# A change to a kernel

A Trainium2 kernel in raw Bass. Each change is traced through the code before it is run; then its result is given, and at the end why.

## The inputs

From the reference program:

~~~python
D_MODEL = 1024
BATCH = 1
SEQ = 256
DEPTH = 1
CHUNK = 64
M_HEADS = 4
M_HEAD_DIM = D_MODEL // M_HEADS
M_WIDTH = M_HEADS * M_HEAD_DIM
CONV_K = 4
SGU_BLOCK = 128
SGU_GROUPS = 4
SGU_WIDTH = D_MODEL
SGU_GROUP_DIM = SGU_WIDTH // SGU_GROUPS
D_FF = 2816
PROJ_SIZES = (M_WIDTH, M_WIDTH, M_WIDTH, M_WIDTH, M_HEADS, M_HEADS, 2 * SGU_WIDTH, D_MODEL, D_MODEL)
N_PROJ = 4 * M_WIDTH + 2 * M_HEADS + 2 * SGU_WIDTH + 2 * D_MODEL
RMS_EPS = 1e-6
LN_EPS = 1e-5
DEPTH_2 = 2
N_EVEN = (DEPTH_2 + 1) // 2
N_ODD = DEPTH_2 // 2
N_SUB = 3
FFN_RES = 0.5
D_FF_2 = ((8 * D_MODEL // 3 + 127) // 128) * 128
POOL_WINDOWS = (2, 4, 8, 16)
POOL_GROUPS = len(POOL_WINDOWS)
POOL_DIM = D_MODEL // 2
POOL_GROUP_DIM = POOL_DIM // POOL_GROUPS
D_SSM = D_MODEL
SSD_HEADDIM = 64
SSD_HEADS = D_SSM // SSD_HEADDIM
SSD_GROUPS = 2
D_STATE = 128
CONV_DIM = D_SSM + 2 * SSD_GROUPS * D_STATE
SSD_CHUNK = 128
IN_AB = POOL_DIM + D_SSM + CONV_DIM + SSD_HEADS
OUT_AB = POOL_DIM + D_SSM
def setup_inputs(seed=0):
    out = dict(first_inputs(seed))
    for name, value in second_inputs(seed + 1).items():
        if name != "x":
            out[name + "_2"] = value
    return out
def setup_inputs(seed=0):
    import zlib
    import numpy as np
    out = dict(_drawn_inputs(seed))
    spreads = {}
    factors = {'mlstm_conv_b': 8.0,
     'mlstm_b_igate': 8.0,
     'mlstm_head_norm_g': 4.352,
     'sgu_norm_g': 4.095,
     'sgu_norm_b': 8.0,
     'ffn2_norm_g': 3.075,
     'pool_scale_2': 7.122,
     'ssd_conv_b_2': 8.0,
     'ssd_d_2': 8.0,
     'ssd_norm_g_2': 4.354,
     'mla_q_norm_g_2': 8.0,
     'mla_kv_norm_g_2': 8.0}
    for name, (base, spread) in spreads.items():
        noise = np.random.default_rng([zlib.crc32(name.encode()), seed]).standard_normal(out[name].shape)
        drawn = base * np.exp(spread * noise) if base else spread * noise
        out[name] = __import__('jax').numpy.asarray(drawn.astype(out[name].dtype))
    for name, factor in factors.items():
        out[name] = (out[name] * factor).astype(out[name].dtype)
    return out
~~~

## The kernel

This version passes the check below. Parts that the changes do not touch are left out, as marked.

~~~python
import numpy as np
import concourse.bass as bass
from concourse import mybir
from contextlib import ExitStack
P = 128
T = 256
W = T + 2
D = 1024
KD = D // P
DFF = 2816
STEPS = DFF // 256
BLK = 2048
# ... lines 13 to 46 left out
def build_program(nc, a_x, a_pos, a_stream, a_mod, a_params, a_consts, a_sgu, a_out, phases=PHASES):
# ... lines 48 to 58 left out
    with ExitStack() as ctx:
# ... lines 60 to 62 left out
        def sem(name):
            if name not in sems:
                sems[name] = ctx.enter_context(nc.semaphore(name))
            return sems[name]
# ... lines 67 to 102 left out
        bank = [ctx.enter_context(nc.psum_tensor(f"bank{i}", [P, 512], F32)) for i in range(8)]
# ... lines 104 to 273 left out
        def act_norm(act, n, split=True, shift=None):
# ... lines 275 to 294 left out
            if split:
                for k in range(KD):
                    act.wait_ge(sem("xn_ready"), ready_before[n] + k + 1)
# ... lines 298 to 354 left out
        def dve_norm(dve, n, g, shift=None, split=True):
# ... lines 356 to 371 left out
            for k in range(KD):
                ins = dve.scalar_tensor_tensor(out=dst[:, k, :], in0=x[:, k, :], scalar=g[:, k:k + 1],
                                               in1=STAT[:, 0:T], op0=ALU.mult, op1=ALU.mult)
                if split:
                    ins.then_inc(sem("xn_ready"), 1)
# ... lines 377 to 421 left out
        def dve_first_remainders(dve):
# ... lines 423 to 428 left out
            for k in range(4, 8):
                dve.tensor_scalar(xh[:, k, :], x[:, k, :], g[:, k:k + 1], None, ALU.mult).then_inc(sem("xn_ready"), 1)
# ... lines 431 to 433 left out
            for k in range(4, 8):
                dve.wait_ge(sem("xn_ready"), k - 3)
# ... lines 436 to 484 left out
        ready_before, b0 = {}, 0
        for n in split_index:
            ready_before[n] = b0
# ... lines 488 to 551 left out
        def pe_first_block(pe, out):
            s = slot_of(0)
            for part, (w, xs) in enumerate(((whi, xh), (whi, xl), (wlo, xh))):
                if part == 2:
                    pe.wait_ge(sem("w_lo_ready"), 1)
                for k in range(KD):
# ... lines 558 to 562 left out
                    if part == 0:
                        pe.wait_ge(sem("xn_rounded" if k < 4 else "xn_ready"), 2 * k + 2 if k < 4 else k - 3)
# ... lines 565 to 828 left out
                dve.tensor_tensor(mod_tab[:, c0:c1], MODP[:, 0:8 * groups], prm("mod_b")[:, c0:c1], ALU.add)\
                   .then_inc(sem("mod_stored"), 1)
            post(F0 + 1, S0, 0)
            def turn(i, with_mod, last):
                    g0 = group0[f]
                    for q in range(2):
                        b = F0 + 2 + 3 * q
                        if with_mod:
                            mod_block(2 * q, g0, i)
                        dve_split(dve, b + 2, i, 6)
                        if with_mod:
                            mod_block(2 * q + 1, g0, i)
                        dve_split(dve, b + 3, i, 6)
                        post(b + 1, S0 + 1 + q, (1 + q) % 2, i, 6, 2)
                        if not (last and q == 1):
                            dve_split(dve, b + 4, i, 6)
                        if with_mod and q == 1:
                            mod_sum(g0, i)
            more = F0 + 33 < N_BLOCKS
            if groups:
                with dve.Fori(0, groups) as i:
                    turn(i, True, False)
            if groups < 5:
                with dve.Fori(groups, 4 + more) as i:
                    turn(i, False, False)
            if not more:
                turn(4, False, True)
            dve_phase_residual(dve, n)
            if groups:
                mod_store()
                dve.wait_ge(sem("mod_stored"), 1 + sum(MOD_GROUPS[e] > 0 for e in range(f)))
        group0, g = {}, 0
        for f in range(6):
            group0[f] = g
            g += MOD_GROUPS[f]
        MIX_ACC = (STAT, MODP, GATE, UP)
        def over(ap, shape):
            return ap.unsqueeze(1).to_broadcast(shape)
        def row_pick(n_rows, r):
            return ident[0:n_rows, r:r + 1].to_broadcast([n_rows, P])
        def act_conv(act, name, src, dst, w, b, t0):
            for m in range(2):
                act.activation(dst[:, m, :], src[:, m, :], ACT.Identity, scale=w[:, 4 * (t0 + m) + 3:4 * (t0 + m) + 4],
                               bias=b[:, t0 + m:t0 + m + 1]).then_inc(sem(name + "_start"), 1)
        def dve_conv(dve, name, src, dst, w, t0, done):
            step = 0
            for s in range(1, 4):
                for m in range(2):
                    wcol = w[:, 4 * (t0 + m) + 3 - s:4 * (t0 + m) + 4 - s]
                    if s == 1 and m == 0:
                        dve.wait_ge(sem(name + "_start"), t0 + 2)
                    elif s > 1:
                        dve.wait_ge(sem(name), done + step - 1)
                    dve.scalar_tensor_tensor(out=dst[:, m, s:T], in0=src[:, m, 0:T - s], scalar=wcol,
                                             in1=dst[:, m, s:T], op0=ALU.mult, op1=ALU.add).then_inc(sem(name), 1)
                    step += 1
        def dve_row_parts(dve, name, src, n, width=T):
            step = sem(name)
            for i, p0 in enumerate((0, 32, 64)):
                part, rest = row_parts[p0:p0 + n, 0:width], src if i == 0 else std[p0:p0 + n, 0:width]
                dve.tensor_copy(part, rest).then_inc(step, 1)
                if i < 2:
                    dve.wait_ge(step, 2 * i + 1)
                    dve.tensor_tensor(std[p0 + 32:p0 + 32 + n, 0:width], rest, part, ALU.subtract).then_inc(step, 1)
                    dve.wait_ge(step, 2 * i + 2)
        def pe_row(pe, out, h, c0, c1, start):
            return pe.matmul(out, row_of3[:, h:h + 1].to_broadcast([96, P]), row_parts[:, c0:c1], start=start, stop=True,
                             skip_group_check=True)
        def pe_mask(pe, out, which):
            lhsT, rhs = (ident_b, mask_b) if which == "maskT" else (mask_b, ident_b)
            return pe.matmul(out, lhsT[:, :], rhs[:, :], start=False, stop=True, skip_group_check=True)
        (qk, v_tok, fo, gsu, sgu_v, pre, e1, p1) = region(
            m1_qk=([P, 16, T], F32), m1_v=([P, 2, D], F32), m1_fo=([P, KD, T], F32), m1_gsu=([P, KD, T], F32),
            m1_sgu_v=([P, 2, D], F32), m1_pre=([P, 2, 2, T], F32), m1_e=([P, 2, 384], F32), m1_p=([P, 2, 384], F32))
        sgu_gb = gsu
        _, merged_hi, _, merged_lo = region(
            m1_over_q=([P, KD, T], F32), m1_merged_hi=([P, KD, T], F32R), m1_over_v=([P, 2, D], F32),
            m1_merged_lo=([P, KD, T], F32R))
        (_, _, yh, yl) = region(m1_y_q=([P, 16, T], F32), m1_y_v=([P, 2, D], F32), m1_yh=([P, KD, T], F32R),
                                m1_yl=([P, KD, T], F32R))
# ... lines 909 to 915 stand in the diff
                if j < 6:
                    pe.wait_ge(sem("m1_evac"), j - 3)
                elif j < 14:
                    pe.wait_ge(sem("m1_conv"), 6 * (j - 5))
                else:
                    pe.wait_ge(sem("m1_evac"), j - 9)
                out = pair((GATE, UP)[j % 2])
                (pe_tok if 12 <= j < 16 else pe_in)(pe, F0 + j, out, **kw)
            def column_sums():
                pe.wait_ge(sem("x_paired"), N_PAIRS * pair_index[n] + N_PAIRS)
                for tt in range(2):
                    mm = pe.matmul(STAT[:, T + tt:T + tt + 1], xm[:, 0, tt * P:tt * P + P], cols[:, 68:69],
                                   start=(tt == 0), stop=True, skip_group_check=True)
                mm.then_inc(sem("x_summed"), 1)
            def spread_factor():
                pe.wait_ge(sem("rstd_ready"), norm_index[n] + 1)
                for tt in range(2):
                    mm = pe.matmul(STAT[:, tt * P:tt * P + P], rstd[:, tt:tt + 1].to_broadcast([P, P]), ident,
                                   start=(tt == 0), stop=True, skip_group_check=True)
                mm.then_inc(sem("rstd_spread"), 1)
            def values():
                for j in range(4):
                    pe_tok(pe, F0 + j, V_OUT[j], xs=(yh, yl), first_pass_waits=rounded_before[n] if j == 0 else None,
                           between=spread_factor if j == 2 else None)
                    if j == 1:
# ... lines 941 to 946 stand in the diff
                mm.then_inc(sem("rows_ready"), 1)
            def ccols():
                pe.wait_ge(sem("m1_row"), 13)
                for tt in range(2):
                    mm = pe.matmul(STAT[:, 4 * tt:4 * tt + 4], rows[0:4, 0, tt * P:tt * P + P], ident[0:4, 0:4],
                                   start=True, stop=True)
                mm.then_inc(sem("m1_ccols"), 1)
            def head_a(h):
                if h >= 1:
                    pe.wait_ge(sem("m1_p"), h)
                else:
                    pe.wait_ge(sem("m1_silu"), 8)
                for st in range(2):
                    for k in range(2):
                        mm = pe.matmul(ACC[0][:, 256 * st:256 * st + T - P * st], qk[:, 8 + 2 * h + k, st * P:st * P + P],
                                       qk[:, 2 * h + k, st * P:T], start=(st == 0 and k == 0), stop=(k == 1),
                                       skip_group_check=True)
                mm.then_inc(sem("m1_scores"), 1)
                if h >= 1:
                    pe.wait_ge(sem("m1_e_ready"), 2 * h)
                if h == 0:
                    pe.wait_ge(sem("m1_row_parts"), 5)
                pe_row(pe, ACC[1][:, 0:T], h, 0, T, True)
                pe_row(pe, ACC[1][:, 256:384], h, P, T, False)
                pe_mask(pe, ACC[1][:, 0:P], "maskT")
                pe_mask(pe, ACC[1][:, 256:384], "maskT").then_inc(sem("m1_bias"), 1)
            def head_b(h):
                if h >= 1:
                    pe.wait_ge(sem("m1_h"), h)
                pe.wait_ge(sem("m1_p"), h + 1)
                p = p1[:, h % 2, :]
                pe.matmul(ACC[3][:, 0:T], ones, p[:, 0:T], start=True, stop=False, skip_group_check=True)
                pe.matmul(ACC[3][:, P:T], ones, p[:, 256:384], start=False, stop=True, skip_group_check=True)
                pe.matmul(ACC[3][:, T:2 * T], row_pick(4, h), rows[0:4, 3, :], start=False, stop=True,
                          skip_group_check=True).then_inc(sem("m1_den"), 1)
                for e in range(2):
                    c = h * DH_M + e * P
                    pe.matmul(ACC[2][:, e * T:e * T + T], v_tok[:, 0, c:c + P], p[:, 0:T], start=(e == 0), stop=False,
                              skip_group_check=True)
                    mm = pe.matmul(ACC[2][:, e * T + P:e * T + T], v_tok[:, 1, c:c + P], p[:, 256:384], start=False,
                                   stop=True, skip_group_check=True)
                mm.then_inc(sem("m1_num"), 1)
            def means():
                pe.wait_ge(sem("m1_p"), 4)
                pe.wait_ge(sem("m1_e_ready"), 8)
                for h in range(HEADS_M):
                    pe.wait_ge(sem("m1_h_paired"), h + 1)
                    pe.matmul(pair(ACC[h // 2])[:, h % 2, :], ones, xm[:, 4 + h, :], start=True, stop=True)\
                      .then_inc(sem("m1_mean"), 1)
            def variances():
                for h in range(HEADS_M):
                    pe.wait_ge(sem("m1_squares_paired"), h + 1)
                    for tt in range(2):
                        c = 2 * h + tt
                        mm = pe.matmul(ACC[2][:, c:c + 1], xm[:, 2 * h, tt * P:tt * P + P], ones[:, 0:1],
                                       start=(h == 0 and tt == 0), stop=True, skip_group_check=True)
                mm.then_inc(sem("m1_var"), 1)
            def spread():
                pe.wait_ge(sem("m1_inv"), 1)
                for h in range(HEADS_M):
                    for tt in range(2):
                        c = 2 * h + tt
                        mm = pe.matmul(pair(ACC[2 + h // 2])[:, h % 2, tt * P:tt * P + P],
                                       cols[:, 32 + c:33 + c].to_broadcast([P, P]), ident,
                                       start=(h % 2 == 0 and tt == 0), stop=True, skip_group_check=True)
                    if h % 2 == 1:
                        mm.then_inc(sem("m1_spread"), 1)
            def sgu():
                pe.wait_ge(sem("m1_centred"), 4)
                pe.wait_ge(sem("m1_normed"), 4)
                pe.wait_ge(sem("m1_sgu_ready"), 2)
                pe.wait_ge(sem("m1_bias_parts"), 5)
                for c in range(KD):
                    for nb in range(2):
                        out = pair(ACC[c // 2])[:, c % 2, nb * P:nb * P + P]
                        pe.matmul(out, sgu_v[:, nb, c * P:c * P + P], prm("sgu_wT")[:, (c // 2) * P:(c // 2) * P + P],
                                  start=True, stop=False, skip_group_check=True)
                        mm = pe_row(pe, out, c // 2, 0, P, False)
                    if c % 2 == 1:
# ... lines 1026 to 1034 stand in the diff
                    ccols()
                if j in HEAD_A:
                    head_a(HEAD_A[j])
                if j in HEAD_B:
                    head_b(HEAD_B[j])
                if j == MEAN_AFTER:
                    means()
                if j == VAR_AFTER:
                    variances()
                if j == SPREAD_AFTER:
                    spread()
                if j == SGU_AFTER:
                    sgu()
            for b in range(MIX1_OUT):
                pe.wait_ge(sem("m1_split"), b + 1)
                pe_out(pe, F0 + MIX1_IN + b, merged_hi[:, 2 * b:2 * b + 2, :], merged_lo[:, 2 * b:2 * b + 2, :], b == 0,
                       b == MIX1_OUT - 1, acc=MIX_ACC, banks_free=("m1_evac", 24) if b == 0 else None)
        def act_mix1(act, n, _):
            F0 = first_block[n]
            ni, g = norm_index[n], prm(GAIN_OF[n])
            act.activation(std[:, 8:9], cols[:, 64:65], ACT.Sqrt)
            for b, (k0, k1) in enumerate(X_TILES):
                act.wait_ge(sem("x_updated"), X_STEPS * (last_stage(n) + 1) - X_STEPS + b + 1)
                for k in range(k0, k1):
                    act.activation(yh[:, k, :], x[:, k, :], ACT.Identity, scale=g[:, k:k + 1]).then_inc(sem("xn_rounded"), 1)
            act_split(act, F0 + 2)
            for half in range(2):
                act_squares(act, half)
            act_split(act, F0 + 3)
            act.wait_ge(sem("x_summed"), ni + 1)
            act.activation(std[:, 0:2], STAT[:, T:T + 2], ACT.Sqrt, bias=cols[:, 64:65]).then_inc(sem("std_ready"), 1)
            act_split(act, F0 + 4)
            def value(j):
                act.wait_ge(sem("w_used"), F0 + j + 1)
                for tt in range(2):
                    ins = act.activation(v_tok[:, tt, 256 * j:256 * j + 256], V_OUT[j][:, tt, :], ACT.Identity,
                                         scale=rstd[:, tt:tt + 1])
                ins.then_inc(sem("m1_evac"), 1)
            act.wait_ge(sem("rstd_ready"), ni + 1)
            value(0)
            value(1)
            for k in range(KD):
                act.wait_ge(sem("xn_ready"), ready_before[n] + k + 1)
                act.activation(xh[:, k, :], xm[:, k, :], ACT.Copy).then_inc(sem("xn_rounded"), 1)
            act_split(act, F0 + 5)
            value(2)
            act_split(act, F0 + 6)
            value(3)
            act.dma_start(sgu_gb[:, :, :], a_sgu.rearrange("p (k t) -> p k t", k=KD)).then_inc(sem("sgu_loaded"), 16)
            r = rows
            def row_chain():
                act.wait_ge(sem("rows_ready"), 1)
                act.wait_ge(sem("m1_masked"), 1)
                for row, p0, bias in ((0, 0, prm("b_i")), (1, 32, prm("b_f"))):
                    act.activation(r[0:4, row, 0:P], MODP[p0:p0 + 4, 0:P], ACT.Identity, bias=bias[p0:p0 + 4, :])
                    act.activation(r[0:4, row, P:T], MODP[64 + p0:68 + p0, P:T], ACT.Identity,
                                   bias=cols[64 + p0:68 + p0, 70:71]).then_inc(sem("m1_row"), 1)
                act.wait_ge(sem("m1_row"), 2)
                act.activation(r[0:4, 2, :], r[0:4, 1, :], ACT.Abs).then_inc(sem("m1_row"), 1)
                act.wait_ge(sem("m1_row"), 3)
                act.activation(r[0:4, 2, :], r[0:4, 2, :], ACT.Exp, scale=-1.0).then_inc(sem("m1_row"), 1)
                act.wait_ge(sem("m1_row"), 4)
                act.activation(r[0:4, 2, :], r[0:4, 2, :], ACT.Ln, bias=cst("ones")[0:4, 0:1]).then_inc(sem("m1_row"), 1)
            def row_end():
                act.wait_ge(sem("m1_row"), 12)
                act.activation(r[0:4, 3, :], r[0:4, 3, :], ACT.Exp, scale=-1.0).then_inc(sem("m1_row"), 1)
            def head_a(h):
                if h == 0:
                    act.wait_ge(sem("m1_cols"), 1)
                if h >= 2:
                    act.wait_ge(sem("m1_p"), h - 1)
                act.wait_ge(sem("m1_bias"), h + 1)
                for st in range(2):
                    c0, c1 = 256 * st, 256 * st + T - P * st
                    act.activation(e1[:, h % 2, c0:c1], ACC[1][:, c0:c1], ACT.Exp,
                                   bias=cols[:, 4 * st + h:4 * st + h + 1]).then_inc(sem("m1_e_ready"), 1)
            def head_b(h):
                act.wait_ge(sem("m1_den"), h + 1)
                if h >= 1:
                    act.wait_ge(sem("m1_h"), h)
                act.activation(std[:, :], ACC[3][:, 0:T], ACT.Abs).then_inc(sem("m1_abs"), 1)
            def blk(j):
                if j >= 5:
                    act_split(act, F0 + j + 2)
                bank_j = pair((GATE, UP)[j % 2])
                if j < 12:
                    i = j - 4
                    act.wait_ge(sem("w_used"), F0 + j + 1)
                    if i >= 2:
                        act.wait_ge(sem("m1_silu"), i - 1)
                    act_conv(act, "m1_conv", bank_j, pre[:, i % 2], prm("conv_w1"), prm("conv_b1"), 2 * i)
                if 5 <= j < 13:
                    i = j - 5
                    act.wait_ge(sem("m1_conv"), 6 * i + 6)
                    act.activation(qk[:, 2 * i:2 * i + 2, :], pre[:, i % 2], ACT.Silu).then_inc(sem("m1_silu"), 1)
                if j < 12:
                    return
                act.wait_ge(sem("w_used"), F0 + j + 1)
                c = (j % 4) * 256
                if j < 16:
                    act.activation(sgu_v[:, :, c:c + 256], bank_j, ACT.Gelu).then_inc(sem("m1_evac"), 1)
                else:
                    if j == 16:
                        for tt in range(2):
                            act.wait_ge(sem("m1_sgu_var"), tt + 1)
                            act.activation(cols[:, 20 + tt:21 + tt], cols[:, 17 + 2 * tt:18 + 2 * tt], ACT.Sqrt,
                                           bias=cols[:, 65:66]).then_inc(sem("m1_sgu_std"), 1)
                    k = 2 * (j % 4)
                    if j < 20:
                        dst, f = fo[:, k:k + 2, :], ACT.Sigmoid
                    elif j < 24:
                        dst, f = pre[:, j % 2], ACT.Sigmoid
                    elif j < 28:
                        dst, f = gsu[:, k:k + 2, :], ACT.Sigmoid
                    else:
                        dst, f = pre[:, j % 2], ACT.Gelu
                    if j == 24:
                        act.wait_ge(sem("m1_sgu_ready"), 2)
                    if 22 <= j < 24:
                        act.wait_ge(sem("m1_gated"), j - 21)
                    if j >= 28:
                        act.wait_ge(sem("m1_gated"), 4 + max(0, j - 29))
                    act.activation(dst, bank_j, f).then_inc(sem("m1_evac"), 1)
            def round_merged(b):
                act.wait_ge(sem("m1_merged"), b + 1)
# ... lines 1160 to 1169 stand in the diff
                if j in HEAD_B:
                    head_b(HEAD_B[j])
                if j == MEAN_AFTER:
                    for h in range(HEADS_M):
                        act.wait_ge(sem("m1_centred"), h + 1)
                        act.activation(xm[:, 2 * h:2 * h + 2, :], qk[:, 2 * h:2 * h + 2, :], ACT.Square)\
                           .then_inc(sem("m1_squared"), 1)
                if j == VAR_AFTER:
                    act.wait_ge(sem("m1_var"), 1)
                    act.activation(cols[:, 24:32], ACC[2][:, 0:8], ACT.Sqrt, scale=1.0 / DH_M, bias=cols[:, 65:66])\
                       .then_inc(sem("m1_std"), 1)
                if j >= 29:
                    round_merged(j - 29)
            round_merged(3)
            for b in range(3):
                act_split(act, F0 + MIX1_IN + 2 + b)
            act_split_halves(act, next_stage(n))
        def dve_mix1(dve, n, _):
            F0 = first_block[n]
            ni, g = norm_index[n], prm(GAIN_OF[n])
            for k in range(KD):
                dve.wait_ge(sem("xn_rounded"), rounded_before[n] + k + 1)
                dve.scalar_tensor_tensor(out=yl[:, k, :], in0=x[:, k, :], scalar=g[:, k:k + 1], in1=yh[:, k, :].bitcast(F32),
                                         op0=ALU.mult, op1=ALU.subtract).then_inc(sem("xn_split"), 1)
                if k == 3:
                    dve_split_half(dve, n, 2)
            dve_split(dve, F0 + 2)
            dve_fold_squares(dve, n)
            dve_split(dve, F0 + 3)
            dve.wait_ge(sem("std_ready"), ni + 1)
            dve.reciprocal(rstd[:, 0:2], std[:, 0:2]).then_inc(sem("rstd_ready"), 1)
            dve_split(dve, F0 + 4)
            dve.wait_ge(sem("rstd_spread"), spread_index[n] + 1)
            for k in range(KD):
                dve.scalar_tensor_tensor(out=xm[:, k, :], in0=x[:, k, :], scalar=g[:, k:k + 1], in1=STAT[:, 0:T],
                                         op0=ALU.mult, op1=ALU.mult).then_inc(sem("xn_ready"), 1)
            for k in range(KD):
                dve.wait_ge(sem("xn_rounded"), rounded_before[n] + KD + k + 1)
                dve.tensor_tensor(xl[:, k, :], xm[:, k, :], xh[:, k, :].bitcast(F32), ALU.subtract).then_inc(sem("xn_split"), 1)
            dve_split(dve, F0 + 5)
            wt = prm("sgu_wT").rearrange("p (g t) -> p g t", g=SGU_G)
            dve.tensor_copy(cols[64:68, 70:71], prm("b_i")[0:4, :])
            dve.tensor_copy(cols[96:100, 70:71], prm("b_f")[32:36, :])
            dve.memset(wt[64:128, :, 0:64], 0.0).then_inc(sem("m1_masked"), 1)
            def row_chain():
                r = rows
                dve.wait_ge(sem("m1_row"), 5)
                dve.tensor_scalar(r[0:4, 3, :], r[0:4, 1, :], 0.0, None, ALU.min).then_inc(sem("m1_row"), 1)
                dve.wait_ge(sem("m1_row"), 6)
                dve.tensor_tensor(r[0:4, 3, :], r[0:4, 3, :], r[0:4, 2, :], ALU.subtract).then_inc(sem("m1_row"), 1)
                dve.wait_ge(sem("m1_row"), 7)
                dve.tensor_tensor_scan(r[0:4, 4, :], ones[0:4, 0:1].to_broadcast([4, T]), r[0:4, 3, :], 0.0,
                                       ALU.mult, ALU.add).then_inc(sem("m1_row"), 1)
                dve.wait_ge(sem("m1_row"), 8)
                dve.tensor_tensor(r[0:4, 0, :], r[0:4, 0, :], r[0:4, 4, :], ALU.subtract).then_inc(sem("m1_row"), 1)
                dve.wait_ge(sem("m1_row"), 9)
                dve.tensor_tensor_scan(r[0:4, 1, :], r[0:4, 0, :], r[0:4, 0, :], 0.0, ALU.max, ALU.max)\
                   .then_inc(sem("m1_row"), 1)
                dve.wait_ge(sem("m1_row"), 10)
                dve.tensor_tensor(r[0:4, 3, :], r[0:4, 4, :], r[0:4, 1, :], ALU.add).then_inc(sem("m1_row"), 1)
                dve.tensor_scalar(r[0:4, 2, :], r[0:4, 1, :], -1.0, None, ALU.mult).then_inc(sem("m1_row"), 1)
            def head_a(h):
                dve.wait_ge(sem("m1_scores"), h + 1)
                dve.wait_ge(sem("m1_e_ready"), 2 * h + 2)
                if h >= 2:
                    dve.wait_ge(sem("m1_num"), h - 1)
                dve.scalar_tensor_tensor(out=p1[:, h % 2, :], in0=ACC[0][:, 0:384], scalar=DH_M ** -0.5,
                                         in1=e1[:, h % 2, :], op0=ALU.mult, op1=ALU.mult).then_inc(sem("m1_p"), 1)
            def head_b(h):
                dve.wait_ge(sem("m1_abs"), h + 1)
                dve.tensor_tensor(rstd[:, :], std[:, :], ACC[3][:, T:2 * T], ALU.max).then_inc(sem("m1_div"), 1)
                dve.wait_ge(sem("m1_div"), 2 * h + 1)
                dve.reciprocal(rstd[:, :], rstd[:, :]).then_inc(sem("m1_div"), 1)
                dve.wait_ge(sem("m1_div"), 2 * h + 2)
                dve.wait_ge(sem("m1_num"), h + 1)
                dve.tensor_tensor(qk[:, 2 * h:2 * h + 2, :], pair(ACC[2]), over(rstd[:, :], [P, 2, T]), ALU.mult)\
                   .then_inc(sem("m1_h"), 1)
            def sgu_stats():
                for tt in range(2):
                    st = rstats[:, tt]
                    dve.wait_ge(sem("m1_evac"), 8)
                    for half in range(2):
                        dve.bn_stats(st[:, 6 * half:6 * half + 6], sgu_v[:, tt, 512 * half:512 * half + 512])\
                           .then_inc(sem("m1_bn"), 1)
                    dve.wait_ge(sem("m1_bn"), 2 * tt + 2)
                    dve.bn_aggr(cols[:, 16 + 2 * tt:18 + 2 * tt], st).then_inc(sem("m1_sgu_var"), 1)
            def sgu_norm(step):
                gb = sgu_gb[:, :, :].rearrange("p k t -> p (k t)")
                tt, i = step // 3, step % 3
                v = sgu_v[:, tt, :]
                if i == 0:
                    dve.wait_ge(sem("m1_sgu_std"), tt + 1)
                    dve.reciprocal(cols[:, 22 + tt:23 + tt], cols[:, 20 + tt:21 + tt]).then_inc(sem("m1_sgu_step"), 1)
                    dve.wait_ge(sem("m1_sgu_step"), 3 * tt + 1)
                    dve.tensor_scalar(v, v, cols[:, 16 + 2 * tt:17 + 2 * tt], cols[:, 22 + tt:23 + tt], ALU.subtract,
                                      ALU.mult).then_inc(sem("m1_sgu_step"), 1)
                elif i == 1:
                    dve.wait_ge(sem("m1_sgu_step"), 3 * tt + 2)
                    dve.wait_ge(sem("sgu_loaded"), 16)
                    dve.tensor_tensor(v, v, gb[:, 0:D], ALU.mult).then_inc(sem("m1_sgu_step"), 1)
                else:
                    dve.wait_ge(sem("m1_sgu_step"), 3 * tt + 3)
                    dve.tensor_tensor(v, v, gb[:, D:2 * D], ALU.add).then_inc(sem("m1_sgu_ready"), 1)
            def blk(j):
                bank_j = pair((GATE, UP)[j % 2])
                if j < 12:
                    dve_conv(dve, "m1_conv", bank_j, pre[:, j % 2], prm("conv_w1"), 2 * (j - 4), 6 * (j - 4))
                elif 20 <= j < 24:
                    k = 2 * (j % 4)
                    dve.wait_ge(sem("m1_evac"), j - 7)
                    dve.tensor_tensor(fo[:, k:k + 2, :], fo[:, k:k + 2, :], pre[:, j % 2], ALU.mult)\
                       .then_inc(sem("m1_gated"), 1)
                elif j >= 28:
                    k = 2 * (j % 4)
                    dve.wait_ge(sem("m1_evac"), j - 7)
                    dve.tensor_tensor(gsu[:, k:k + 2, :], gsu[:, k:k + 2, :], pre[:, j % 2], ALU.mult)\
                       .then_inc(sem("m1_gated"), 1)
            def finish_heads(b):
                for h in (2 * b, 2 * b + 1):
                    hp = qk[:, 2 * h:2 * h + 2, :]
                    dve.wait_ge(sem("m1_spread"), b + 1)
                    dve.tensor_tensor(hp, hp, over(pair(ACC[2 + b])[:, h % 2, :], [P, 2, T]), ALU.mult)\
                       .then_inc(sem("m1_normed"), 1)
                for k in range(4 * b, 4 * b + 4):
                    if k % 2 == 0:
                        dve.wait_ge(sem("m1_normed"), k // 2 + 1)
                    if k == 0:
                        dve.wait_ge(sem("m1_gated"), 4)
                    dve.scalar_tensor_tensor(out=qk[:, k, :], in0=qk[:, k, :], scalar=prm("head_g")[:, k:k + 1],
                                             in1=fo[:, k, :], op0=ALU.mult, op1=ALU.mult).then_inc(sem("m1_branch"), 1)
            def merge(b):
                k = 2 * b
                dve.wait_ge(sem("m1_sgu_mixed"), b + 1)
                dve.wait_ge(sem("m1_gated"), 4 + b + 1)
                dve.wait_ge(sem("m1_branch"), k + 2)
                dve.tensor_tensor(xm[:, k:k + 2, :], pair(ACC[b]), gsu[:, k:k + 2, :], ALU.mult).then_inc(sem("m1_sum"), 1)
                dve.wait_ge(sem("m1_sum"), b + 1)
                dve.tensor_tensor(xm[:, k:k + 2, :], xm[:, k:k + 2, :], qk[:, k:k + 2, :], ALU.add)\
                   .then_inc(sem("m1_merged"), 1)
            def merged_rest(b):
                dve.wait_ge(sem("m1_rounded"), b + 1)
                dve.tensor_tensor(merged_lo[:, 2 * b:2 * b + 2, :], xm[:, 2 * b:2 * b + 2, :],
                                  merged_hi[:, 2 * b:2 * b + 2, :].bitcast(F32), ALU.subtract).then_inc(sem("m1_split"), 1)
# ... lines 1313 to 1322 stand in the diff
                    dve.wait_ge(sem("m1_ccols"), 1)
                    dve.tensor_copy(cols[:, 0:8], STAT[:, 0:8]).then_inc(sem("m1_cols"), 1)
                if j == 15:
                    sgu_stats()
                if j in HEAD_A:
                    head_a(HEAD_A[j])
                if j in HEAD_B:
                    head_b(HEAD_B[j])
                if j == MEAN_AFTER - 1:
                    for h in range(HEADS_M):
                        dve.wait_ge(sem("m1_h"), h + 1)
                        dve.tensor_tensor(xm[:, 4 + h, :], qk[:, 2 * h, :], qk[:, 2 * h + 1, :], ALU.add)\
                           .then_inc(sem("m1_h_paired"), 1)
                if j == MEAN_AFTER:
                    for h in range(HEADS_M):
                        dve.wait_ge(sem("m1_mean"), 2 * (h // 2) + 2)
                        hp = qk[:, 2 * h:2 * h + 2, :]
                        mean = over(ACC[h // 2][:, (h % 2) * T:(h % 2) * T + T], [P, 2, T])
                        dve.scalar_tensor_tensor(out=hp, in0=mean, scalar=-1.0 / DH_M, in1=hp, op0=ALU.mult, op1=ALU.add)\
                           .then_inc(sem("m1_centred"), 1)
                if 16 <= j < 22:
                    sgu_norm(j - 16)
                if j == VAR_AFTER - 1:
                    for h in range(HEADS_M):
                        dve.wait_ge(sem("m1_squared"), h + 1)
                        dve.tensor_tensor(xm[:, 2 * h, :], xm[:, 2 * h, :], xm[:, 2 * h + 1, :], ALU.add)\
                           .then_inc(sem("m1_squares_paired"), 1)
                if j == VAR_AFTER:
                    dve.wait_ge(sem("m1_std"), 1)
                    dve.reciprocal(cols[:, 32:40], cols[:, 24:32]).then_inc(sem("m1_inv"), 1)
                if j in (24, 25):
                    finish_heads(j - 24)
                if j == 26:
                    dve_row_parts(dve, "m1_bias_parts", prm("sgu_bs")[0:4, :], 4, P)
                if j >= 28:
                    merge(j - 28)
                if j >= 29:
                    merged_rest(j - 29)
            merged_rest(3)
            for b in range(3):
                dve_split(dve, F0 + MIX1_IN + 2 + b)
            dve_phase_residual(dve, n)
        (xbc, pu, zs, x_tok, cb, pre2, e2, p2, cat_hi, cat_lo) = region(
            m2_xbc=([P, 12, T], F32), m2_pu=([P, 4, T], F32), m2_zs=([P, KD, T], F32), m2_x_tok=([P, 2, D], F32),
            m2_cb=([P, 2, 384], F32), m2_pre=([P, 2, 2, T], F32), m2_e=([P, 2, 384], F32), m2_p=([P, 4, 384], F32),
            m2_cat_hi=([P, 4, T], F32R), m2_cat_lo=([P, 4, T], F32R))
        NEG_A, DT_C = 0, 32
        POOLED = (MODP, STAT)
        M2_ROWS_AFTER = 6
        SSD_STEPS = {9: ((), (), (0,), (1,)), 10: ((2,), (3,), (4,), (5,)), 11: ((6,), (7,), (8,), (9,)),
                     12: ((10,), (11,), (12, 13), (14, 15, 16))}
        m2_y = pre2[:, :, :, :].rearrange("p a b t -> p (a b) t")
        def head_bank(h):
            return ACC[3] if h == 2 else ACC[h % 2]
        def pe_mix2(pe, n, _):
            F0 = first_block[n]
            pe_norm(pe, n)
            def blk(j, **kw):
                if 2 <= j < 8:
                    pe.wait_ge(sem("m2_conv"), 6 * (j - 1))
                elif j >= 8:
                    pe.wait_ge(sem("m2_evac"), j - 7)
                pe_in(pe, F0 + j, pair((GATE, UP)[j % 2]), beside=beside(j), **kw)
            def beside(j):
                if j == 8:
                    return lambda quarter: quarter == 1 and columns()
                return (lambda quarter: steps(SSD_STEPS[j][quarter])) if j in SSD_STEPS else None
            def steps(hs):
                for h in hs:
                    if h < SSD_H:
                        bias(h)
                    if h >= 3 and h % 2 == 1:
                        pair_of_heads((h - 3) // 2)
                    if h == SSD_H:
                        pair_of_heads(h // 2 - 1)
            def squares_sum(g):
                if g == 0:
                    pe.wait_ge(sem("m2_e_ready"), 2 * SSD_H)
                for k in range(4 * g, 4 * g + 4):
                    if k % 2 == 0:
# ... lines 1403 to 1493 left out
        def act_mix2(act, n, _):
# ... lines 1495 to 1497 left out
            def row_chain():
                act.wait_ge(sem("rows_ready"), 2)
                for p0 in (0, 64):
                    ins = act.activation(cols[p0:p0 + 16, 67:68], MODP[64:80, T:T + 1], ACT.Identity, bias=cols[64:80, 70:71])
                ins.then_inc(sem("shift_column"), 1)
                act.wait_ge(sem("shift_column"), 2)
                act.activation(r[0:16, 0, 0:P], MODP[0:16, 0:P], ACT.Identity, bias=cols[0:16, 67:68])
                act.activation(r[0:16, 0, P:T], MODP[64:80, P:T], ACT.Identity, bias=cols[64:80, 67:68])\
                   .then_inc(sem("m2_row"), 1)
                act.activation(rstd[0:16, 0:1], prm("a_log")[0:16, :], ACT.Exp).then_inc(sem("m2_row"), 1)
                act.wait_ge(sem("m2_row"), 2)
                act.activation(r[0:16, 1, :], r[0:16, 0, :], ACT.Abs).then_inc(sem("m2_row"), 1)
                act.wait_ge(sem("m2_row"), 3)
                act.activation(r[0:16, 1, :], r[0:16, 1, :], ACT.Exp, scale=-1.0).then_inc(sem("m2_row"), 1)
                act.wait_ge(sem("m2_row"), 4)
                act.activation(r[0:16, 1, :], r[0:16, 1, :], ACT.Ln, bias=cst("ones")[0:16, 0:1]).then_inc(sem("m2_row"), 1)
# ... lines 1514 to 1542 left out
            for j in range(MIX2_IN):
# ... lines 1544 to 1561 left out
                if j == M2_ROWS_AFTER:
                    row_chain()
# ... lines 1564 to 1628 left out
        def dve_mix2(dve, n, _):
# ... lines 1630 to 1632 left out
            def row_chain():
                dve.wait_ge(sem("m2_row"), 5)
                dve.tensor_scalar(r[0:16, 2, :], r[0:16, 0, :], 0.0, None, ALU.max).then_inc(sem("m2_row"), 1)
                dve.wait_ge(sem("m2_row"), 6)
                dve.tensor_tensor(r[0:16, 3, :], r[0:16, 2, :], r[0:16, 1, :], ALU.add).then_inc(sem("m2_row"), 1)
                dve.wait_ge(sem("m2_row"), 7)
                dve.tensor_scalar(r[0:16, 0, :], r[0:16, 3, :], rstd[0:16, 0:1], -1.0, ALU.mult, ALU.mult)\
                   .then_inc(sem("m2_row"), 1)
                dve.wait_ge(sem("m2_row"), 8)
                dve.tensor_tensor_scan(r[0:16, 4, :], ones[0:16, 0:1].to_broadcast([16, T]), r[0:16, 0, :], 0.0,
                                       ALU.mult, ALU.add).then_inc(sem("m2_row"), 1)
# ... lines 1644 to 1669 left out
            for j in range(MIX2_IN):
# ... lines 1671 to 1687 left out
                if j == M2_ROWS_AFTER:
                    row_chain()
# ... lines 1690 to 2209 left out
        PE = {"ffn": lambda pe, n, f: (pe_ffn_later if n in FACTOR_LATER else pe_ffn)(pe, n, f, MOD_GROUPS[f]), "final": lambda pe, n, f: n in norm_index and pe_norm(pe, n),
              "mix1": pe_mix1, "mix2": pe_mix2, "mix3": pe_mix3}
# ... lines 2212 to 2407 left out
~~~

## The check

Each version is built for the chip and then run in the instruction-level simulator with its race detector on. The run must end, and the outputs must be finite and agree with the reference within bounds. A version can fail by a data race, a semaphore race, a deadlock, NaN or inf, wrong values, a read of memory that it has not written, or a refusal by the build. The simulator fills memory that was never written with NaN and refuses most reads of bytes that still belong to an earlier tile.

## Change 1, to the kernel above

~~~diff
--- before.py
+++ after.py
@@ -909,7 +909,7 @@
         V_OUT = tuple(pair(b) for b in (GATE, UP, ACC[2], ACC[3]))
         HEAD_A = {12: 0, 14: 1, 16: 2, 18: 3}
         HEAD_B = {13: 0, 15: 1, 17: 2, 19: 3}
-        ROWS_AFTER, CCOLS_AFTER, MEAN_AFTER, VAR_AFTER, SPREAD_AFTER, SGU_AFTER = 8, 10, 20, 22, 23, 27
+        ROWS_AT, CCOLS_AFTER, MEAN_AFTER, VAR_AFTER, SPREAD_AFTER, SGU_AFTER = 4, 10, 20, 22, 23, 27
         def pe_mix1(pe, n, _):
             F0 = first_block[n]
             def blk(j, **kw):
@@ -941,6 +941,7 @@
                         column_sums()
             def gates():
                 for k in range(KD):
+                    pe.wait_ge(sem("xn_ready"), ready_before[n] + k + 1)
                     for tt in range(2):
                         mm = pe.matmul(MODP[64 * tt:64 * tt + 64, tt * P:tt * P + P], prm("w_if")[:, k * 64:k * 64 + 64],
                                        xm[:, k, tt * P:tt * P + P], start=(k == 0), stop=(k == KD - 1), skip_group_check=True)
@@ -1026,9 +1027,9 @@
                         mm.then_inc(sem("m1_sgu_mixed"), 1)
             values()
             for j in range(4, MIX1_IN):
+                if j == 4:
+                    gates()
                 blk(j, **({"first_pass_waits": rounded_before[n] + KD} if j == 4 else {}))
-                if j == 5:
-                    gates()
                 if j in (5, 11, 28):
                     pe_apart(pe, MODP[:, T:T + P])
                 if j == CCOLS_AFTER:
@@ -1160,10 +1161,10 @@
                 act.activation(merged_hi[:, 2 * b:2 * b + 2, :], xm[:, 2 * b:2 * b + 2, :], ACT.Copy)\
                    .then_inc(sem("m1_rounded"), 1)
             for j in range(4, MIX1_IN):
+                if j == ROWS_AT:
+                    row_chain()
                 blk(j)
-                if j == ROWS_AFTER:
-                    row_chain()
-                if j == ROWS_AFTER + 1:
+                if j == ROWS_AT:
                     row_end()
                 if j in HEAD_A:
                     head_a(HEAD_A[j])
@@ -1313,10 +1314,10 @@
             for j in range(4, MIX1_IN):
                 if j >= 4:
                     dve_split(dve, F0 + j + 2)
+                if j == ROWS_AT:
+                    row_chain()
                 blk(j)
-                if j == ROWS_AFTER:
-                    row_chain()
-                if j == ROWS_AFTER + 1:
+                if j == ROWS_AT + 1:
                     dve.wait_ge(sem("m1_row"), 12)
                     dve_row_parts(dve, "m1_row_parts", rows[0:4, 2, :], 4)
                 if j == CCOLS_AFTER:
~~~

### Trace

1. The hunks in order.
   - The constants: `ROWS_AFTER = 8` becomes `ROWS_AT = 4`.
   - PE `gates()`: a wait on `xn_ready` is added before each k. It touches `xm`, `w_if`, bank MODP columns 0:256 and `rows_ready`.
   - PE loop: `gates()` moves from after `blk(5)` to before `blk(4)`. `pe_apart(pe, MODP[:, T:T+P])` stays at j = 5, 11, 28.
   - ACT loop: `row_chain()` moves from after `blk(8)` to before `blk(4)`, and `row_end()` from after `blk(9)` to after `blk(4)`. They touch MODP, `rows`, `m1_row`.
   - DVE loop: `row_chain()` moves before `blk(4)`, and the row parts move from j = 9 to j = 5. They touch `rows`, `row_parts`, `std`.

2. New wait. Does `xn_ready` reach `ready_before[n] + k + 1`? DVE increments it once per k on `xm[:, k, :]`, after `rstd_spread`. PE gives `rstd_spread` inside `values()`, at `between=spread_factor if j == 2`, which precedes `gates()`. For k = 0, 3, 7 the targets are base+1, base+4, base+8, the same values ACT waits for before its copies into `xh`. The old position got this order through `blk(4)` and `xn_rounded`; the explicit wait replaces it. The reads of `xm` are closed.

3. Is MODP free when `gates()` writes it earlier? The printed feed-forward code reads MODP on DVE in `mod_store` and then waits on `mod_stored`. The current stage's `xn_ready` comes later on that same queue, so PE writes after it. Closed for the printed readers.

4. Is there a cycle at j = 4?
   - ACT: `row_chain` waits for `rows_ready` 1 and `m1_masked` 1, raises `m1_row` to 5, does `blk(4)`, then waits for 12.
   - PE: `gates()` needs only step 2's wait, and comes before `blk(4)`.
   - DVE: `m1_masked` is raised before the loop. After `dve_split(F0 + 6)`, `row_chain` waits for 5 and its seven instructions bring the count to 12. Its `blk(4)` waits for `m1_conv_start`, raised by ACT's `blk(4)`, which stands before `row_end`.
   - ACT's `act_split(act, F0 + 6)` stands before `value(3)`, so it does not lie behind the row chain.

   The count is 2 (Identity) + 3 (Abs, Exp, Ln) + 7 + 1 = 13, as `ccols` expects. No printed wait closes a cycle.

5. Row parts at j = 5. `rows[0:4, 2, :]` is finished at count 12 and `dve.wait_ge(sem("m1_row"), 12)` is kept. `dve_row_parts` also writes `std` from partition 32 on. The previous use, `std[:, 0:2]`, was read by DVE's reciprocal for `rstd_ready`, before these instructions; a long chain of waits through `rstd_spread` lies between. The next ACT write to `std` is in `head_b(0)` at j = 13, after `m1_den`, which follows PE's `head_a(0)` and its wait for `m1_row_parts` 5. Closed. `ones`, `cols[.., 70:71]` and the gate biases are prepared before `m1_masked`.

6. Conv buffers. ACT's `blk(4)` waits for `w_used` F0+5 and writes `pre[:, 0]`. The row chain does not use `pre`. Moving it in front only delays the convolution. `ccols` writes STAT at j = 10 after `m1_row` 13, and STAT's `xm` readers finished before `gates()`. Closed.

7. Now the moved reads of MODP against every PE use of that bank. ACT reads `MODP[p0:p0 + 4, 0:P]` and `MODP[64 + p0:68 + p0, P:T]` for p0 = 0 and 32, so partitions in all four quadrants. PE then runs `blk(4)`, `blk(5)` and `pe_apart(pe, MODP[:, T:T + P])`. The body of `pe_apart` is left out; the call is handed a PSUM access pattern on PE, and PE can only write PSUM, so columns 256:384 of the same bank are a write. `bank` tensors are `[P, 512]` F32, one 2 KiB bank each, and MODP is used with columns up to at least 384, so both halves share a bank.

8. What ordered these before? ACT's old `row_chain` came after its `blk(8)`, which waits for `w_used` F0+9. PE had issued `pe_apart` at j = 5 before `blk(8)`, and the Trainium skill's TensorE page states that MATMULs complete in program order. So the write had ended before the read. For j = 11, `ccols` at j = 10 waits for `m1_row` 13, after the reads.

9. What orders them now? The read begins after `rows_ready`, which precedes `blk(4)` on PE, so ACT no longer waits for j = 5. In the other direction, PE would have to wait for ACT's row chain before the j = 5 `pe_apart`.
   - `blk(4)`: `m1_evac` ≥ 1, raised by `value(0)`; first-pass `xn_rounded`, raised before `act_split(act, F0 + 5)`. Both precede the row chain on ACT.
   - `blk(5)`: `m1_evac` ≥ 2, from `value(1)`, also earlier. Its weights F0+5 are split by ACT and DVE before the loop.
   - `blk(6)`: `m1_conv` ≥ 6. DVE's convolution needs ACT's `blk(4)`, after `row_chain`. This is the first wait that orders PE behind the reads, and it comes one trip after the `pe_apart` at j = 5.

   So on the printed lines nothing orders ACT's reads of MODP with that PE write.

10. Do disjoint columns excuse it? The Trainium skill's PSUM page says that two engines on one bank and 32-partition quadrant at once collide even at disjoint columns, and that the hardware does not arbitrate. The kernel guards by bank elsewhere: `dve.wait_ge(sem("m1_mean"), 2 * (h // 2) + 2)` waits for both halves of a bank before either is read. A hidden wait within `pe_apart` could order it, but nothing printed shows one. Two weight blocks lie between on PE, so the accesses may well be far apart in time; that is distance and not an order.

11. Values: the row arithmetic is unchanged. `gates()` gives quadrants 0–1 and 2–3 their own first matmul, and a later `pe_apart` leaves columns 0:256 alone. Nothing points to wrong finite values.

12. Weighing. Semaphore counts, progress and the earlier `xm` reads hold. The one fault is the unordered pair on bank MODP: ACT's gate reads against PE's `pe_apart` at j = 5, previously ordered through `w_used` F0+9 and now ordered by neither side. A detector that judges by order and by bank should report a PSUM conflict; the remaining doubt is the hidden body of `pe_apart` and whether accesses separated in time are reported. The forecast is a data race.

Verdict before the run: it fails with a data race (chance of passing: 27 in 100).

### Result

The version failed with a data race.

~~~text
PsumBankConflict: PSUM bank conflict (core 0): PE WRITE(bank7) and the earlier Activation READ(bank7) both use PSUM bank 7, partitions 0-31, and nothing orders them: the earlier instruction is Activation instruction #104 and engine PE is only synchronized with Activation instructions through #97.
Prior Instruction I-9922 : ACT Activation wait:S[m1_masked]>=1 out=[dt.float32@rows_set:[[1280, 4], [1, 128]]] in=[dt.float32@bank7_set:[[512, 4], [1, 128]], dt.float32@params_set+112:[[2980, 4], [1, 1]], 1, 0] func=ActivationFunctionType.Identity 
Current Instruction I-1535 :  PE Matmult out=[dt.float32@bank7_set+256:[[512, 128], [1, 128]]] in=[dt.bfloat16@ident_b_set:[[128, 128], [1, 128]], dt.bfloat16@ident_b_set:[[128, 128], [1, 128]]] start_tensor_calc=True stop_tensor_calc=True tile_size=(128, 128) tile_position=(0, 0) 
~~~

## Trying a fix

Steps 7 to 10 found it: I-9922 is ACT's read `MODP[p0:p0 + 4, 0:P]` (#104), I-1535 is PE's `pe_apart` write at `bank7_set+256`, with PE synchronized only through Activation #97. PE needs `m1_row` 2, which follows all four MODP reads, before `pe_apart` at j = 5.

~~~diff
--- before.py
+++ after.py
@@ -1031,4 +1031,6 @@
                     gates()
                 blk(j, **({"first_pass_waits": rounded_before[n] + KD} if j == 4 else {}))
+                if j == 5:
+                    pe.wait_ge(sem("m1_row"), 2)
                 if j in (5, 11, 28):
                     pe_apart(pe, MODP[:, T:T + P])
~~~

The fourth ACT read raises `m1_row` to 2, so the wait puts all four reads before the write. Later increments follow ACT's own wait for 2, so the count is safe. ACT needs only `gates()`, `m1_masked` and earlier work to reach 2, so no printed cycle forms. The j = 11 call stays behind count 13. The remaining risk is a second conflict in left-out code, such as another use of bank 7 or `row_parts`. Chance of passing: 87 in 100.

The patched version passed the check.

The run confirms that waiting for `m1_row` 2 orders the `pe_apart` write at j = 5 behind all four gate reads, with no second fault reported; the patched version was not run on a chip. It cures the fault and keeps every move of the change. It gives up only the freedom of that write and PE's later work to start before the reads end. Moving the j = 5 call behind `blk(6)`, which waits for `m1_conv` 6, would order the write as well, but what the call is for stands in left-out lines.

## Why change 1 failed

The deciding rule, in the Trainium skill's PSUM page, is ordering per bank and 32-partition quadrant, disjoint columns included. Before the change, ACT's wait for `w_used` F0+9 in `blk(8)` protected the reads. That page says the chip raises `PSUM_COLLISION` and can return wrong read data if the accesses overlap; whether these do was not run.

The trace in hindsight. Step 9 decided it, with step 10 for the disjoint columns. A side claim is false: step 6's "STAT's `xm` readers finished before `gates()`". The new wait is per k, so the eighth reader is only known finished at the k = 7 wait inside `gates()`; the order before `ccols` still holds. The counts 2 + 3 + 7 + 1 = 13 and the five `m1_row_parts` increments recount correctly.

Steps 7 and 10 left the body of `pe_apart` open. The message settles it: a matmul writes 128 columns at offset 256 with no order between it and the read, and the checker reports order rather than distance. Step 3 covers printed readers of MODP only; the failing run raised no complaint there before it stopped, and the patched version passed the whole check.

To carry over. When an engine's PSUM reads are moved earlier, list every access by another engine to the same bank and 32-partition quadrants, disjoint columns included, between the producer and the first wait that puts that other engine behind the reads. The old order may have come from an unrelated semaphore such as `w_used`.
